# A change to a kernel

A Trainium2 kernel in raw Bass for eight cores. Each change is traced through the code before it is run; then its result is given, and at the end why.

## The inputs

From the reference program:

~~~python
D_MODEL = 2048
BATCH = 32
SEQ = 256
DEPTH = 1
DEC_BATCH = 2
DEC_SEQ = 1024
PAST_LEN = 256
GRID_W = 64
D_SSM = 1024
SSM_CH = 16
SSM_GROUPS = D_SSM // SSM_CH
SSM_STATE = 64
N_HEADS = 8
N_KV_HEADS = 2
HEAD_DIM = 128
Q_PER_KV = N_HEADS // N_KV_HEADS
D_ATTN = N_HEADS * HEAD_DIM
D_KV = N_KV_HEADS * HEAD_DIM
WINDOW = 128
BLOCK = 128
D_FF = 5632
CONV_WIDTH = 3
ROPE_THETA = 10000.0
EPS = 1e-6
NEG_INF = -1e30
IN_COLS = D_SSM + D_ATTN + 2 * D_KV + 2 * D_MODEL
def setup_inputs(seed: int = 0) -> dict:
    key = jax.random.key(seed)
    ks = jax.random.split(key, 32)
    nrm = jax.random.normal
    f32 = jnp.float32
    L = DEPTH
    lam_im_base = math.pi * jnp.arange(SSM_STATE, dtype=f32)
    return {
        'x_prompt': nrm(ks[0], (BATCH, SEQ, D_MODEL), f32),
        'x_sample': nrm(ks[1], (DEC_BATCH, DEC_SEQ, D_MODEL), f32),
        'cache_k': nrm(ks[2], (DEC_BATCH, L, PAST_LEN, N_KV_HEADS, HEAD_DIM), f32),
        'cache_v': nrm(ks[3], (DEC_BATCH, L, PAST_LEN, N_KV_HEADS, HEAD_DIM), f32),
        'state_ssm_re': 0.1 * nrm(ks[4], (DEC_BATCH, L, 2, SSM_GROUPS, SSM_STATE), f32),
        'state_ssm_im': 0.1 * nrm(ks[5], (DEC_BATCH, L, 2, SSM_GROUPS, SSM_STATE), f32),
        'c': nrm(ks[6], (DEC_BATCH, D_MODEL), f32),
        'c_ctx': nrm(ks[7], (D_MODEL,), f32),
        'norm_mix_g': 1.0 + 0.01 * nrm(ks[8], (L, D_MODEL), f32),
        'norm_ffn_g': 1.0 + 0.01 * nrm(ks[9], (L, D_MODEL), f32),
        'w_mod': 0.5 * D_MODEL ** -0.5 * nrm(ks[10], (L, D_MODEL, 6 * D_MODEL), f32),
        'b_mod': 0.01 * nrm(ks[11], (L, 6 * D_MODEL), f32),
        'w_in': D_MODEL ** -0.5 * nrm(ks[12], (L, D_MODEL, IN_COLS), f32),
        'ssm_lambda_re': -0.5 + 0.01 * nrm(ks[13], (L, 2, SSM_GROUPS, SSM_STATE), f32),
        'ssm_lambda_im': lam_im_base + 0.01 * nrm(ks[14], (L, 2, SSM_GROUPS, SSM_STATE), f32),
        'ssm_log_dt': jax.random.uniform(ks[15], (L, 2, SSM_GROUPS), f32,
                                         minval=math.log(1e-3), maxval=math.log(1e-1)),
        'ssm_b_re': (2 * SSM_CH) ** -0.5 * nrm(ks[16], (L, 2, SSM_GROUPS, SSM_STATE, SSM_CH), f32),
        'ssm_b_im': (2 * SSM_CH) ** -0.5 * nrm(ks[17], (L, 2, SSM_GROUPS, SSM_STATE, SSM_CH), f32),
        'ssm_c_re': SSM_STATE ** -0.5 * nrm(ks[18], (L, 2, SSM_GROUPS, SSM_CH, SSM_STATE), f32),
        'ssm_c_im': SSM_STATE ** -0.5 * nrm(ks[19], (L, 2, SSM_GROUPS, SSM_CH, SSM_STATE), f32),
        'ssm_d': nrm(ks[20], (L, D_SSM), f32),
        'w_glu': D_SSM ** -0.5 * nrm(ks[21], (L, D_SSM, D_SSM), f32),
        'attn_sink': 0.5 * nrm(ks[22], (L, N_HEADS), f32),
        'w_ssm_o': D_SSM ** -0.5 * nrm(ks[23], (L, D_SSM, D_MODEL), f32),
        'w_attn_o': D_ATTN ** -0.5 * nrm(ks[24], (L, D_ATTN, D_MODEL), f32),
        'w_out': D_MODEL ** -0.5 * nrm(ks[25], (L, D_MODEL, D_MODEL), f32),
        'w_up': D_MODEL ** -0.5 * nrm(ks[26], (L, D_MODEL, 2 * D_FF), f32),
        'conv_w': CONV_WIDTH ** -0.5 * nrm(ks[27], (L, CONV_WIDTH, 2 * D_FF), f32),
        'conv_b': 0.01 * nrm(ks[28], (L, 2 * D_FF), f32),
        'w_down': D_FF ** -0.5 * nrm(ks[29], (L, D_FF, D_MODEL), f32),
        'final_norm_g': 1.0 + 0.01 * nrm(ks[30], (D_MODEL,), f32),
    }
~~~

## The kernel

This version passes the check below. Parts that the changes do not touch are left out, as marked.

~~~python
import math
import numpy as np
import concourse.bass as bass
import concourse.mybir as mybir
from concourse.bass_utils import run_bass_kernel_spmd
F32 = mybir.dt.float32
BF16 = mybir.dt.bfloat16
ACT = mybir.ActivationFunctionType
ALU = mybir.AluOpType
AX = mybir.AxisListType
NTOK = 1280
NJ = 160
TB = [(0, 480), (480, 480), (960, 320)]
TBF = [(0, 512), (512, 512), (1024, 256)]
D = 2048
DFF = 5632
GC = 8
NG = 64 // GC
SCALE = 128 ** -0.5
EPS = 1e-6
PI = math.pi
IN_SPECS = {
# ... lines 23 to 34 left out
OUT_SPECS = {"yT": (128, 16, NTOK), "kTo": (256, NTOK), "vTo": (256, NTOK), "hfin": (128, 2, 64, 5)}
# ... lines 36 to 42 left out
class Book:
# ... lines 44 to 54 left out
    def done(self, name, *keys, by=1):
        n = self.now[name] = self.now.get(name, 0) + by
        for k in keys:
            self.value[name, k] = n
        return self.sem(name), by
    def at(self, name, key):
        return self.sem(name), self.value.get((name, key), 1 if self.first else None)
class Banks:
    def __init__(self, book, psum, ids):
        self.book = book
        self.psum = psum
        self.ids = ids
        self.n = 0
        self.held = {}
    def take(self, e, name, key):
        i = self.ids[self.n % len(self.ids)]
        self.n += 1
        if i in self.held:
            e.wait_ge(*self.book.at(*self.held[i]))
# ... lines 74 to 79 stand in the diff
def emit(nc, value, place):
    book = Book(nc, value, place)
    done, at = book.done, book.at
    din = {k: nc.dram_tensor(k, list(s), F32, kind="ExternalInput").ap() for k, s in IN_SPECS.items()}
    dout = {k: nc.dram_tensor(k, list(s), F32, kind="ExternalOutput").ap() for k, s in OUT_SPECS.items()}
    def scr(name, shape, dt=F32):
        return nc.dram_tensor(name, list(shape), dt).ap()
# ... lines 87 to 90 left out
    x1_T = scr("x1_T", [2048, NTOK])
    x2_T = scr("x2_T", [2048, NTOK])
    slab_T = scr("slab_T", [2, NG, 128, NSLAB])
    base0 = (nc.sbuf_base + 31) // 32 * 32
    cur = [base0]
    def tile(name, n, dt=F32):
        t = nc.alloc_sbuf_tensor_at(name, [128, n], dt, offset=cur[0]).ap()
        cur[0] += (n * (4 if dt == F32 else 2) + 31) // 32 * 32
        assert cur[0] <= 229344, (name, cur[0])
        return t
    psum = nc.alloc_psum_tensor("psum", [128, 4096], F32).ap()
    psum_b = psum.bitcast(BF16)
    ring = Banks(book, psum, [4, 5, 6, 7])
    wring = Banks(book, psum, [0, 1, 2, 3])
    def bank(i):
        return psum[:, i * 512:(i + 1) * 512]
    def flat(name):
        src = din[name]
        if len(src.shape) == 3:
            return src.rearrange("p a b -> p (a b)")
        if len(src.shape) == 4:
            return src.rearrange("p a b c -> p (a b c)")
        return src
# ... lines 114 to 120 left out
    sgn = const("sgn", "sgn_f")
    ident_b = tile("ident_b", 128, BF16)
    ones_b = tile("ones_b", 128, BF16)
    psw_b = tile("psw_b", 128, BF16)
    scb = tile("scb", 32, BF16)
    modv = tile("modv", 192)
# ... lines 127 to 132 stand in the diff
    BASE = cur[0]
    scv = scb.rearrange("p (k c) -> p k c", c=2)
    modv3 = modv.rearrange("p (c t) -> p c t", t=2)
    a1v = a1.rearrange("p (k t) -> p k t", t=2)
    a2v = a2.rearrange("p (k t) -> p k t", t=2)
    gv = gvec.rearrange("p (a k) -> p a k", a=3)
    sh1 = modv3[:, 0:16, :]
    g1 = modv3[:, 32:48, :]
    sh2 = modv3[:, 48:64, :]
    g2 = modv3[:, 80:96, :]
# ... lines 143 to 146 left out
    def part_a(t):
        return ij(t)[:, :, 0:128]
    def part_b(t):
        return ij(t)[:, :, 128:NJ]
    worder = [("wmod", b) for b in range(16)] + [("wu", b) for b in range(4)]
    fills = []
    nmod = 16
    for i, (nm, b) in enumerate([("wqk", b) for b in range(6)] + [("wgs", b) for b in range(8)] + [("wga", b) for b in range(8)]):
        worder.append((nm, b))
        fills += [(nm, m, ti) for m in (2 * b, 2 * b + 1) for ti in range(3)]
        for _ in range(1 + i % 2 if i < 20 else 1):
            if nmod < 48:
                worder.append(("wmod", nmod))
                fills.append(("wmod", nmod, 0))
                nmod += 1
    assert nmod == 48
    n_mix = len(worder)
    worder += [("wglu", b) for b in range(2)]
    for b in range(4):
        worder += [("wso", b), ("wao", b)]
# ... lines 167 to 174 stand in the diff
    def wsem(nm, b):
        return "w%d" % (windex[nm, b] % NS)
    def pool_weights(e, lo, hi):
        for i in range(lo, hi):
            nm, b = worder[i]
            n = int(np.prod(IN_SPECS[nm][2:]))
            if i >= NS:
# ... lines 182 to 187 stand in the diff
        for who in ("pe", "act", "dve", "sp"):
            e.wait_ge(*at("stage_" + who, p))
    cur[0] = XM
    ssmb_t = tile("ssmb_f", 2048)
    pre = {nm: tile("pre_" + nm, 64) for nm in ("dt", "th", "mg", "c", "s", "inv", "nre", "nim", "fre", "fim", "ta", "tb", "tc")}
    for nm, n in (("pc", 9), ("ps", 9), ("rp", 9), ("rn", 8), ("Rc", 10), ("Rs", 10), ("t1", 16), ("t2", 16)):
        pre[nm] = tile("pre_" + nm, n * 64)
    assert cur[0] <= BASE
    cur[0] = BASE
# ... lines 197 to 199 left out
    for nm, n in (("Pc", 17), ("Ps", 17)):
# ... lines 201 to 215 left out
    cur[0] = BASE
# ... lines 217 to 244 left out
    zt_at = cur[0]
    zt = tile("zt", GC * NJ)
    cur[0] = zt_at
# ... lines 248 to 253 left out
    cur[0] = BASE + 2 * NTOK * 2
# ... lines 255 to 264 left out
    cv3 = const("cv", "cv_b", BF16).rearrange("p (t c) -> p t c", t=2)
    Pq = [tile("Pq%d" % i, NTOK) for i in range(2)]
    Qq = [tile("Qq%d" % i, NTOK) for i in range(2)]
    NP = 3
    pex = [tile("pex%d" % i, 656, BF16) for i in range(NP)]
    pT = [tile("pT%d" % i, 640, BF16) for i in range(NP)]
# ... lines 271 to 283 stand in the diff
    acc = {"a": tile("accA", NTOK), "b": tile("accB", NTOK)}
    edl = {"a": tile("edlA", NJ), "b": tile("edlB", NJ)}
    edr = {"a": tile("edrA", NJ), "b": tile("edrB", NJ)}
# ... lines 287 to 302 stand in the diff
            e.dma_start(out=t, in_=flat(nm)).then_inc(*done("const0", "all", by=16))
        for bi in range(4):
            e.dma_start(out=x3[:, :, bi * 320:(bi + 1) * 320], in_=din["xT"][:, :, bi * 320:(bi + 1) * 320]).then_inc(
                *done("ld_x0%d" % bi, "x", by=16))
            if bi == 1:
                e.dma_start(out=ssmb_t, in_=din["ssmb"][0].rearrange("p a n -> p (a n)")).then_inc(*done("ld_b", 0, by=16))
        for d in range(2):
            e.wait_ge(*at("pre_dve", (d, "end")))
            e.dma_start(out=slab_T[d].rearrange("q p n -> p q n"), in_=PS3).then_inc(*done("st_slab", d, by=16))
            if d == 0:
                e.dma_start(out=ssmb_t, in_=din["ssmb"][1].rearrange("p a n -> p (a n)")).then_inc(*done("ld_b", 1, by=16))
        e.wait_ge(*at("st_slab", 1))
    def pool_consts(e):
        e.dma_start(out=ident_b, in_=din["ident"]).then_inc(*done("const_b", "all", by=16))
        e.dma_start(out=psw_b, in_=din["psw"]).then_inc(*done("const_b", "all", by=16))
    psm = bank(0)
    def pe_mod_a(e, b):
        if b == 0:
            e.wait_ge(*at("scb", "all"))
        e.wait_ge(*at(wsem("wmod", b), ("wmod", b)))
        wv = weights("wmod", b, 16)
        for mi in range(2):
            ci = b * 2 + mi
            for k in range(16):
                mm = e.matmul(psm[:, ci * 2:ci * 2 + 2], lhsT=wv[:, k, mi * 128:(mi + 1) * 128], rhs=scv[:, k, :],
                              start=(k == 0), stop=(k == 15))
        mm.then_inc(*done("pe_lin", ("w", "wmod", b)))
    def pe_norm1(e, bi):
        if bi == 0:
            e.wait_ge(*at("ones", "all"))
        sq3 = sq_t.rearrange("p (k t) -> p k t", k=16)
        ps = ring.take(e, "n1_act", ("rt", bi))
        e.wait_ge(*at("n1_act", ("sq", bi)))
# ... lines 336 to 343 left out
    def act_norm1(e, bi):
# ... lines 345 to 347 left out
        e.activation(out=sq_t.rearrange("p (k t) -> p k t", k=16), in_=x3[:, :, bi * 320:(bi + 1) * 320], func=ACT.Square).then_inc(
            *done("n1_act", ("sq", bi)))
        e.wait_ge(*at("n1_pe", bi))
        if bi >= 1:
            e.wait_ge(*at("n1_dve", ("rstd", bi - 1)))
        e.activation(out=rt_t, in_=ring.of("n1_act", ("rt", bi))[:, :320], func=ACT.Sqrt, scale=1.0 / D, bias=EPS).then_inc(
            *done("n1_act", ("rt", bi)))
    def dve_norm1(e, bi):
        xb = x3[:, :, bi * 320:(bi + 1) * 320]
        e.wait_ge(*at("n1_act", ("rt", bi)))
        if bi >= 1:
            e.wait_ge(*at("n1_dve", ("xn", bi - 1)))
        e.reciprocal(out=rs_t, in_=rt_t).then_inc(*done("n1_dve", ("rstd", bi)))
# ... lines 361 to 380 left out
    def act_apply1(e):
        e.wait_ge(*at("gain", ("A", 1)))
        for k in range(1, 16, 2):
            for ci, part in ((0, part_a), (1, part_b)):
                e.activation(out=part(xm3[:, k, :]), in_=part(x3[:, k, :]), func=ACT.Identity, scale=a1v[:, k, ci:ci + 1],
                             bias=sh1[:, k, ci:ci + 1]).then_inc(*done("xm_act", k))
    def act_pre(e, d):
        S = pre
# ... lines 389 to 403 left out
        S = pre
# ... lines 405 to 478 left out
        for nm, by, sc, of_ in (("L7imS", rp, sg_p, ps_), ("LCreS", rn, sg_p, pc), ("LCim", rn, -1.0, ps_)):
# ... lines 480 to 504 left out
        e.reciprocal(out=S["inv"], in_=S["ta"]).then_inc(*s)
# ... lines 506 to 546 left out
    def pe_fills(e, n):
        for nm, m, ti in next_fills("pe", n):
            if nm == "wmod":
                ps = ring.take(e, "ev_act", (nm, m, ti))
                e.wait_ge(*at(wsem(nm, m), (nm, m)))
                wv = weights(nm, m, 16)
# ... lines 553 to 562 left out
            wv = weights(nm, b, 16)
            ps = ring.take(e, "ev_act", (nm, m, ti))
# ... lines 565 to 570 left out
    def act_fills(e, n):
        for nm, m, ti in next_fills("act", n):
            ps = ring.of("ev_act", (nm, m, ti))
            e.wait_ge(*at("pe_lin", (nm, m, ti)))
            if nm == "wmod":
                for mi in range(2):
                    ci = 2 * m + mi
# ... lines 578 to 584 left out
            if is_v(nm, m):
                to = vT3[:, m - 10, :].rearrange("p (j i) -> p i j", i=8)[:, t0 // NJ:(t0 + n_) // NJ, :]
# ... lines 587 to 589 left out
    def sp_fills(e, n):
        for nm, m, ti in next_fills("sp", n):
# ... lines 592 to 597 left out
            if nm == "wqk":
                if m < 10:
                    e.dma_start(out=qk_T[m * 128:(m + 1) * 128, t0:t0 + n_], in_=stage[i % NSG][:, :n_]).then_inc(*done(st, i, by=16))
                if m >= 8:
                    to = dout["kTo" if m < 10 else "vTo"]
# ... lines 603 to 607 left out
    def pe_u(e, m):
# ... lines 609 to 611 left out
        wv = weights("wu", b, 16)
        for ti, (t0, n_) in enumerate(TB):
            ps = ring.take(e, "ev_act", ("wu", m, ti))
# ... lines 615 to 623 left out
        for ti, (t0, n_) in enumerate(TB):
# ... lines 625 to 632 left out
    def sp_u_back(e, m):
        src = u_T[m * 128:(m + 1) * 128, :].rearrange("(g c) (s j) -> s c g j", g=GC, s=8)
# ... lines 635 to 646 left out
        for nm, t in CONST1:
# ... lines 648 to 720 left out
    def pe_swap(e, w, src, r):
        for q in range(2):
            ps = ring.take(e, "ss_act", ("sw" + w, r, q))
# ... lines 724 to 734 left out
    def pe_turn(e, w, src, r):
        for q in range(2):
            ps = ring.take(e, "ss_act", ("W" + w, r, q))
# ... lines 738 to 749 left out
    def pe_m(e, r):
        for q in range(2):
            ps = ring.take(e, "ss_dve", ("mask", r, q))
# ... lines 753 to 757 left out
    def pe_wu(e, r, t):
# ... lines 759 to 762 left out
        for w, src in (("st", Wst), ("sw", Wsw)):
            ps = wring.take(e, "ss_dve", ("WU" + w, r, t))
# ... lines 765 to 806 left out
    def pe_sel(e, r):
        gc, d = rounds[r]
        ps = ring.take(e, "ss_dve", ("sel", r))
# ... lines 810 to 822 left out
    def pe_y(e, gc, t):
        lo, hi = TRIO[t]
        r = 2 * gc
        ps = ring.take(e, "ss_act", ("y", gc, t))
# ... lines 827 to 850 left out
    def sp_z(e, gc):
        to = z_T[gc * 128:(gc + 1) * 128, :].rearrange("(g c) (i j) -> i c g j", g=GC, i=8)
# ... lines 853 to 990 left out
        for nm, t in (("ropeC", ropeC), ("ropeS", ropeS), ("sink", sink)):
# ... lines 992 to 1022 left out
    def dve_rope_sum(e, h):
# ... lines 1024 to 1026 left out
        if h < 8:
            to = qT3[:, h, :].rearrange("p (j i) -> p i j", i=8)
# ... lines 1029 to 1123 left out
        e.reciprocal(out=stat[t % 6][:, 2:3], in_=stat[t % 6][:, 1:2]).then_inc(*done("at_dve", ("rec", t)))
# ... lines 1125 to 1129 left out
    def dve_oT(e, t):
        h, qt = tiles[t]
        e.wait_ge(*at("at_pe", ("oT", t)))
        to = ij(osrc[:, h, :])[:, :, qt * 16:(qt + 1) * 16].rearrange("p i j -> p j i")
# ... lines 1134 to 1193 left out
    mtiles = [("mrg", m, ti) for m in range(16) for ti in range(3)]
    otiles = [("wout", m, ti) for m in range(16) for ti in range(3)]
    NG_ = len(gtiles)
    def pe_linear(e, nm, nblk, Kc, NB, src_k, evac):
        for b in range(nblk):
            e.wait_ge(*at(wsem(nm, b), (nm, b)))
            wv = weights(nm, b, Kc)
            for mi in range(NB // 128):
                m = b * (NB // 128) + mi
                for ti, (t0, n) in enumerate(TB):
                    ps = ring.take(e, evac, (nm, m, ti))
                    for k in range(Kc):
                        mm = e.matmul(ps[:, :n], lhsT=wv[:, k, mi * 128:(mi + 1) * 128], rhs=src_k(k)[:, t0:t0 + n],
                                      start=(k == 0), stop=(k == Kc - 1))
                    if mi == NB // 128 - 1 and ti == 2:
                        mm.then_inc(*done("pe_lin", (nm, m, ti), ("w", nm, b)))
                    else:
                        mm.then_inc(*done("pe_lin", (nm, m, ti)))
    def pe_merge(e):
        e.wait_ge(*at("ld_z", "all"))
        pe_linear(e, "wglu", 2, 8, 512, lambda k: zsrc[:, k, :], "ev_act")
        e.wait_ge(*at("glu", ("wglu", 7, 2)))
        for b in range(4):
            e.wait_ge(*at(wsem("wso", b), ("wso", b)))
            e.wait_ge(*at(wsem("wao", b), ("wao", b)))
            wS, wA = weights("wso", b, 8), weights("wao", b, 8)
            for mi in range(4):
                m = b * 4 + mi
                for ti, (t0, n) in enumerate(TB):
                    psA = ring.take(e, "ev_dve", ("mrgA", m, ti))
                    psB = ring.take(e, "ev_dve", ("mrgB", m, ti))
# ... lines 1225 to 1227 left out
                    mm.then_inc(*done("pe_lin", ("mrgA", m, ti)))
                    for k in range(8):
                        mm = e.matmul(psB[:, :n], lhsT=wA[:, k, mi * 128:(mi + 1) * 128], rhs=osrc[:, k, t0:t0 + n],
                                      start=(k == 0), stop=(k == 7))
                    if mi == 3 and ti == 2:
                        mm.then_inc(*done("pe_lin", ("mrgB", m, ti), ("w", "wso", b), ("w", "wao", b)))
                    else:
                        mm.then_inc(*done("pe_lin", ("mrgB", m, ti)))
        e.wait_ge(*at("mrg", ("mrg", 15, 2)))
# ... lines 1237 to 1243 stand in the diff
                e.wait_ge(*at("glu", gtiles[i - NST]))
            e.dma_start(out=aux[i % NST][:, :n], in_=z_T[m * 128:(m + 1) * 128, t0:t0 + n]).then_inc(*done(aux_slot(i), i, by=16))
        for j, (nm, m, ti) in enumerate(mtiles):
            t0, n = TB[ti]
            i = NG_ + 2 * j
            for w in range(2):
                if j < 3:
                    e.wait_ge(*at("glu", gtiles[i + w - NST]))
                else:
# ... lines 1253 to 1280 stand in the diff
            e.wait_ge(*at("pe_lin", key))
# ... lines 1282 to 1290 stand in the diff
            nm, m, ti = key
            t0, n = TB[ti]
            e.wait_ge(*at("ev_act", key))
            e.wait_ge(*at(aux_slot(i), i))
            e.tensor_tensor(out=z2src[:, m, t0:t0 + n], in0=stg[i % NST][:, :n], in1=aux[i % NST][:, :n], op=ALU.mult).then_inc(
                *done("glu", key))
        for j in range(len(mtiles) + 1):
            if j < len(mtiles):
                nm, m, ti = mtiles[j]
                t0, n = TB[ti]
                i = NG_ + 2 * j
                if j < 3:
                    e.wait_ge(*at("glu", gtiles[-1]))
                else:
                    e.wait_ge(*at("mrg", mtiles[j - 3]))
                for w, part in enumerate(("mrgA", "mrgB")):
                    e.wait_ge(*at("pe_lin", (part, m, ti)))
                    e.wait_ge(*at(aux_slot(i + w), i + w))
                    e.tensor_tensor(out=stg[(i + w) % NST][:, :n], in0=ring.of("ev_dve", (part, m, ti))[:, :n], in1=aux[(i + w) % NST][:, :n],
                                    op=ALU.mult).then_inc(*done("ev_dve", (part, m, ti)))
            if j >= 1:
                nm, m, ti = mtiles[j - 1]
                t0, n = TB[ti]
                i = NG_ + 2 * (j - 1)
# ... lines 1315 to 1407 stand in the diff
                                          rhs=xm2v[:, k, t0:t0 + n], start=(k == 0), stop=(k == 15))
                    if mi == 1:
                        mm.then_inc(*done("pe_lin", ("up", m, w), ("w", "wup" + w, b)))
                    else:
                        mm.then_inc(*done("pe_lin", ("up", m, w)))
    def act_up(e):
        e.wait_ge(*at("const7", "all"))
        for m in range(44):
            for w, base in (("a", 0), ("b", 2048)):
                cm = m if w == "a" else m + 44
                e.wait_ge(*at("pe_lin", ("up", m, w)))
                if m > 0:
                    e.wait_ge(*at("up_dve", ("act", m - 1)))
                e.activation(out=acc[w], in_=psum[:, base:base + NTOK], func=ACT.Identity, scale=convw[:, 1, cm:cm + 1],
                             bias=convb[:, cm:cm + 1]).then_inc(*done("up_act", ("c", m, w)))
            e.wait_ge(*at("up_dve", ("er", m, "a")))
            e.activation(out=acc["a"], in_=acc["a"], func=ACT.Silu).then_inc(*done("up_act", ("silu", m)))
    def dve_up(e):
        e.wait_ge(*at("const7", "all"))
        for m in range(44):
            for w, base in (("a", 0), ("b", 2048)):
                cm = m if w == "a" else m + 44
                hp = psum[:, base:base + NTOK]
                A = acc[w]
                e.wait_ge(*at("up_act", ("c", m, w)))
                if m > 0:
                    e.wait_ge(*at("up_dve", ("er", m - 1, w)))
                e.scalar_tensor_tensor(out=edl[w][:, 1:NJ], in0=hp[:, 1120:1279], scalar=convw[:, 0, cm:cm + 1], in1=edge[:, 0, 1:NJ],
                                       op0=ALU.mult, op1=ALU.mult).then_inc(*done("up_dve", ("l", m, w)))
                e.scalar_tensor_tensor(out=edr[w][:, 0:NJ - 1], in0=hp[:, 1:NJ], scalar=convw[:, 2, cm:cm + 1], in1=edge[:, 1, 0:NJ - 1],
                                       op0=ALU.mult, op1=ALU.mult).then_inc(*done("up_dve", ("lr", m, w)))
                e.scalar_tensor_tensor(out=A[:, NJ:NTOK], in0=hp[:, 0:NTOK - NJ], scalar=convw[:, 0, cm:cm + 1], in1=A[:, NJ:NTOK],
                                       op0=ALU.mult, op1=ALU.add).then_inc(*done("up_dve", ("ml", m, w)))
                e.wait_ge(*at("up_dve", ("ml", m, w)))
                e.scalar_tensor_tensor(out=A[:, 0:NTOK - NJ], in0=hp[:, NJ:NTOK], scalar=convw[:, 2, cm:cm + 1], in1=A[:, 0:NTOK - NJ],
                                       op0=ALU.mult, op1=ALU.add).then_inc(*done("up_dve", ("r", m, w)))
                e.wait_ge(*at("up_dve", ("r", m, w)))
                e.tensor_tensor(out=A[:, 1:NJ], in0=A[:, 1:NJ], in1=edl[w][:, 1:NJ], op=ALU.add).then_inc(*done("up_dve", ("el", m, w)))
                e.tensor_tensor(out=A[:, 1120:1279], in0=A[:, 1120:1279], in1=edr[w][:, 0:NJ - 1], op=ALU.add).then_inc(
                    *done("up_dve", ("er", m, w)))
# ... lines 1448 to 1512 stand in the diff
    def sp(e):
        sp_start(e)
        step(e, "sp", 0)
        sp_mix(e)
        step(e, "sp", 1)
# ... lines 1518 to 1531 stand in the diff
        pe_mix(e)
        step(e, "pe", 1)
        pe_att(e)
# ... lines 1535 to 1548 stand in the diff
        act_pre(e, 0)
        act_norm1(e, 0)
        act_norm1(e, 1)
        act_pre(e, 1)
        act_norm1(e, 2)
        act_norm1(e, 3)
        act_apply1(e)
        step(e, "act", 0)
        act_mix(e)
        step(e, "act", 1)
# ... lines 1559 to 1571 stand in the diff
        dve_norm1(e, 0)
        dve_norm1(e, 1)
        dve_pre(e, 1)
        dve_norm1(e, 2)
        dve_norm1(e, 3)
        dve_modv_a(e)
        dve_apply1(e)
        step(e, "dve", 0)
        dve_mix(e)
        step(e, "dve", 1)
# ... lines 1582 to 1601 stand in the diff
        block.scalar(act)
        block.vector(dve)
        block.gpsimd(pool)
def build():
    value, place = {}, {}
    emit(bass.Bass("TRN2", target_bir_lowering=False), value, place)
# ... lines 1608 to 1617 left out
def kernel(x_prompt, x_sample, cache_k, cache_v, state_ssm_re, state_ssm_im, c, c_ctx,
# ... lines 1619 to 1664 left out
        bi = bim[d].transpose(1, 0, 2).reshape(64, 1024)
# ... lines 1666 to 1700 left out
    for core in range(8):
# ... lines 1702 to 1717 left out
        edge = np.ones((128, 2, NJ), np.float32)
# ... lines 1719 to 1748 left out
        m.update(bm=bm, mask=mask, edge=edge, ropeC=np.ascontiguousarray(rC[:, tok]), ropeS=np.ascontiguousarray(rS[:, tok]), ckT=ck, cv=cv)
# ... lines 1750 to 1764 left out
    for core in range(8):
# ... lines 1766 to 1779 left out
        for (sidx_, t0) in seqs:
# ... lines 1781 to 1789 left out
~~~

## The check

Each version is built for the chip and then run in the instruction-level simulator with its race detector on. The run must end, and the outputs must be finite and agree with the reference within bounds. A version can fail by a data race, a semaphore race, a deadlock, NaN or inf, wrong values, a read of memory that it has not written, or a refusal by the build. The simulator fills memory that was never written with NaN and refuses most reads of bytes that still belong to an earlier tile. The race detector takes semaphore waits and drains, with what follows from them, as order. Queue order serves between TensorE's matmuls and transposes, except in the row-tile case below; on another engine it does not order a compute instruction's write after an earlier compute instruction's read, whatever the distance. It also counts as data races, when nothing orders them, two engines on one PSUM bank and 32-partition quadrant, reads included; two matmuls from different row tiles of one tiling mode into one bank and quadrant; and two Pool instructions in which different Q7 cores both read or both write the same 16 partitions, the cores being counted from each operand's start partition. A wait on an engine's compute instruction covers its earlier compute instructions. Most reads of SBUF or PSUM bytes last written under another tensor's name are refused, padding included.

## Change 1, to the kernel above

~~~diff
--- before.py
+++ after.py
@@ -74,6 +74,10 @@
         self.held[i] = (name, key)
         self.book.place[name, key] = i
         return self.psum[:, i * 512:(i + 1) * 512]
+    def cleared(self, e, banks):
+        for i in banks:
+            if i in self.held:
+                e.wait_ge(*self.book.at(*self.held[i]))
     def of(self, name, key):
         i = self.book.place.get((name, key), 0)
         return self.psum[:, i * 512:(i + 1) * 512]
@@ -127,6 +131,7 @@
     a1 = tile("a1", 32)
     a2 = tile("a2", 32)
     NS = 4
+    WB = cur[0]
     wbuf = [tile("wbuf%d" % i, 4096, BF16) for i in range(NS)]
     XM = cur[0]
     xm3 = tile("xm", 16 * NTOK, BF16).rearrange("p (k t) -> p k t", k=16)
@@ -167,8 +172,8 @@
     worder += [("wout", b) for b in range(8)]
     for b in range(22):
         worder += [("wupa", b), ("wupb", b)]
-    worder += [("wdown", b) for b in range(32)]
     windex = {w: i for i, w in enumerate(worder)}
+    assert [windex[w] % NS for w in (("wupa", 20), ("wupb", 20), ("wupa", 21), ("wupb", 21))] == [0, 1, 2, 3]
     def weights(nm, b, k):
         n = int(np.prod(IN_SPECS[nm][2:]))
         return wbuf[windex[nm, b] % NS][:, :n].rearrange("p (k n) -> p k n", k=k)
@@ -182,6 +187,17 @@
                 e.wait_ge(*at("pe_lin", ("w",) + worder[i - NS]))
             e.dma_start(out=wbuf[i % NS][:, :n], in_=din[nm][b].rearrange("p k n -> p (k n)")).then_inc(
                 *done("w%d" % (i % NS), (nm, b), by=16))
+    def pool_wdown(e):
+        for b in range(32):
+            if b == 0:
+                e.wait_ge(*at("pe_lin", ("w", "wupa", 20)))
+            if b == 1:
+                e.wait_ge(*at("pe_lin", ("w", "wupb", 20)))
+            if b == 2:
+                e.wait_ge(*at("pe_lin", ("w", "wupa", 21)))
+            if b >= NDS:
+                e.wait_ge(*at("pe_lin", ("w", "wdown", b - NDS)))
+            e.dma_start(out=wd[b % NDS], in_=din["wdown"][b].rearrange("p k n -> p (k n)")).then_inc(*done("wd%d" % (b % NDS), b, by=16))
     def arrive(e, who, p):
         e.drain().then_inc(*done("stage_" + who, p))
     def meet(e, p):
@@ -271,13 +287,27 @@
     stat = [tile("stat%d" % i, 8) for i in range(6)]
     ob = [tile("ob%d" % i, 128, BF16) for i in range(NP)]
     v3 = v_tm.rearrange("p (t c) -> p t c", c=256)
+    END = 229344
     cur[0] = XM
     msrc = tile("msrc", 16 * NTOK, BF16).rearrange("p (k t) -> p k t", k=16)
     cur[0] = BASE + 2 * NTOK * 2 + 2 * 8 * NTOK * 2
     z2src = tile("z2src", 8 * NTOK, BF16).rearrange("p (k t) -> p k t", k=8)
     NST = 6
+    free_at = cur[0]
+    cur[0] = END - 2 * NST * 480 * 4 - 4 * NTOK * 4 - 2 * NTOK * 2
+    sqs = [tile("sqs%d" % i, NTOK) for i in range(2)]
+    rt = tile("rt", NTOK)
+    rs = tile("rs", NTOK)
+    ssq_b = tile("ssq_b", NTOK, BF16)
     stg = [tile("stg%d" % i, 480) for i in range(NST)]
     aux = [tile("aux%d" % i, 480) for i in range(NST)]
+    x1 = []
+    x1_free = []
+    for m in range(16):
+        cur[0] = END - 2 * NST * 480 * 4 - 4 * NTOK * 4 - 2 * NTOK * 2 - (m + 1) * NTOK * 4
+        x1_free.append(cur[0] >= free_at)
+        x1.append(tile("x1_%d" % m, NTOK))
+    assert cur[0] >= BASE
     cur[0] = XM
     xm2v = tile("xm2", 16 * NTOK, BF16).rearrange("p (k t) -> p k t", k=16)
     act3 = tile("act", 44 * NTOK, BF16).rearrange("p (k t) -> p k t", k=44)
@@ -287,16 +317,23 @@
     convw = const("convw", "convw_f").rearrange("p (w c) -> p w c", w=3)
     convb = const("convb", "convb_f")
     edge = const("edge", "edge_f").rearrange("p (w j) -> p w j", w=2)
-    cur[0] = XM
-    dst_ = [tile("dstg%d" % i, 480) for i in range(NST)]
-    daux = [tile("daux%d" % i, 480) for i in range(NST)]
-    def rms_tiles(tag):
-        return [(tile("%s_x%d" % (tag, i), 16 * 320), tile("%s_sq%d" % (tag, i), 16 * 320, BF16),
-                 tile("%s_rt%d" % (tag, i), 320), tile("%s_rs%d" % (tag, i), 320)) for i in range(2)]
-    cur[0] = BASE
-    n2 = rms_tiles("n2")
-    cur[0] = BASE
-    nf = rms_tiles("nf")
+    ffn_end = cur[0]
+    NDS = 3
+    cur[0] = WB
+    wd = [tile("wd%d" % i, 22 * 128, BF16) for i in range(NDS)]
+    row_at = [XM + i * NTOK * 4 for i in range(8)] + [BASE + 44 * NTOK * 2 + i * NTOK * 4 for i in range(4)]
+    row_at += [WB + NDS * 22 * 256 + i * NTOK * 4 for i in range(3)] + [BASE]
+    assert row_at[11] + NTOK * 4 <= END and row_at[14] + NTOK * 4 <= XM
+    x2 = []
+    for m in range(16):
+        cur[0] = row_at[m]
+        x2.append(tile("x2_%d" % m, NTOK))
+    cur[0] = row_at[11] + NTOK * 4
+    fsq = tile("fsq", 480, BF16)
+    cur[0] = BASE + NTOK * 4
+    frt = tile("frt", NTOK)
+    frs = tile("frs", NTOK)
+    fsq_b = tile("fsq_b", NTOK, BF16)
     CONST0 = (("cond", cond_f), ("bmod", bmod), ("gvec", gvec), ("sgn", sgn), ("ssmp", ssmp_t), ("psw", psw_f), ("mmask", mmask))
     def sp_start(e):
         for nm, t in CONST0:
@@ -1237,7 +1274,12 @@
         pe_linear(e, "wout", 8, 16, 256, lambda k: msrc[:, k, :], "ev_dve")
     def aux_slot(i):
         return "ld_x%d" % (i % NST)
+    def sp_x1_load(e, m):
+        e.dma_start(out=x1[m], in_=din["xT"][:, m, :]).then_inc(*done("ld_x1_%d" % m, "x", by=16))
     def sp_merge(e):
+        for m in range(16):
+            if x1_free[m]:
+                sp_x1_load(e, m)
         for i, (nm, m, ti) in enumerate(gtiles):
             t0, n = TB[ti]
             if i >= NST:
@@ -1253,28 +1295,15 @@
                     e.wait_ge(*at("ev_dve", (("mrgA", "mrgB")[w],) + mtiles[j - 3][1:]))
                 e.dma_start(out=aux[(i + w) % NST][:, :n], in_=sg_T[2048 * w + m * 128:2048 * w + (m + 1) * 128, t0:t0 + n]).then_inc(
                     *done(aux_slot(i + w), i + w, by=16))
-        base = NG_ + 2 * len(mtiles)
-        def store(j):
-            nm, m, ti = otiles[j]
-            t0, n = TB[ti]
-            i = base + j
-            e.wait_ge(*at("ev_dve", otiles[j]))
-            e.dma_start(out=x1_T[m * 128:(m + 1) * 128, t0:t0 + n], in_=stg[i % NST][:, :n]).then_inc(*done("st_x%d" % (i % NST), j, by=16))
-        for j, (nm, m, ti) in enumerate(otiles):
-            t0, n = TB[ti]
-            i = base + j
-            if j < NST:
-                jj = len(mtiles) - 3 + j // 2
-                e.wait_ge(*at("ev_dve", (("mrgA", "mrgB")[j % 2],) + mtiles[jj][1:]))
-            else:
-                e.wait_ge(*at("ev_dve", otiles[j - NST]))
-            e.dma_start(out=aux[i % NST][:, :n], in_=din["xT"][:, m, t0:t0 + n]).then_inc(*done(aux_slot(i), i, by=16))
-            if j >= 5:
-                store(j - 5)
-        for j in range(len(otiles) - 5, len(otiles)):
-            store(j)
-        for j in range(len(otiles) - NST, len(otiles)):
-            e.wait_ge(*at("st_x%d" % ((base + j) % NST), j))
+        e.wait_ge(*at("pe_lin", ("mrgB", 15, 2)))
+        for m in range(16):
+            if not x1_free[m]:
+                sp_x1_load(e, m)
+        for nm, t in (("convw", convw), ("convb", convb), ("edge", edge)):
+            e.dma_start(out=t, in_=din[nm]).then_inc(*done("const7", "all", by=16))
+        for m in range(16):
+            e.wait_ge(*at("ev_dve", ("wout", m, 2)))
+            e.dma_start(out=x1_T[m * 128:(m + 1) * 128, :], in_=x1[m]).then_inc(*done("st_x1", "all", by=16))
     def act_merge(e):
         for i, key in enumerate(gtiles):
             n = TB[key[2]][1]
@@ -1282,9 +1311,18 @@
             if i >= NST:
                 e.wait_ge(*at("glu", gtiles[i - NST]))
             e.activation(out=stg[i % NST][:, :n], in_=ring.of("ev_act", key)[:, :n], func=ACT.Sigmoid).then_inc(*done("ev_act", key))
+        for m in range(16):
+            for t0, n, ti in ([(0, NTOK, 2)] if m < 15 else [(t0, n, ti) for ti, (t0, n) in enumerate(TB)]):
+                e.wait_ge(*at("ev_dve", ("wout", m, ti)))
+                if m == 0:
+                    e.wait_ge(*at("mrg", mtiles[-1]))
+                if m >= 2:
+                    e.wait_ge(*at("n2_dve", ("ssq", m - 1)))
+                e.activation(out=sqs[1 if m == 0 else 0][:, t0:t0 + n], in_=x1[m][:, t0:t0 + n], func=ACT.Square).then_inc(
+                    *done("n2_act", ("sq", m, ti)))
     def gated(e, to, ps, gate, x, m, t0, n, key):
         for ci, part in ((0, part_a), (1, part_b)):
-            e.scalar_tensor_tensor(out=part(to[:, :n]), in0=part(ps[:, :n]), scalar=gate[:, m, ci:ci + 1], in1=part(x[:, :n]),
+            e.scalar_tensor_tensor(out=part(to), in0=part(ps[:, :n]), scalar=gate[:, m, ci:ci + 1], in1=part(x),
                                    op0=ALU.mult, op1=ALU.add).then_inc(*done("ev_dve", key))
     def dve_merge(e):
         for i, key in enumerate(gtiles):
@@ -1315,93 +1353,77 @@
                 e.wait_ge(*at("ev_dve", ("mrgB", m, ti)))
                 e.tensor_tensor(out=msrc[:, m, t0:t0 + n], in0=stg[i % NST][:, :n], in1=stg[(i + 1) % NST][:, :n], op=ALU.add).then_inc(
                     *done("mrg", mtiles[j - 1]))
-        base = NG_ + 2 * len(mtiles)
-        for j, key in enumerate(otiles):
-            nm, m, ti = key
-            t0, n = TB[ti]
-            i = base + j
-            if j >= NST:
-                e.wait_ge(*at("st_x%d" % (i % NST), j - NST))
-            else:
-                e.wait_ge(*at("mrg", mtiles[len(mtiles) - 3 + j // 2]))
-            e.wait_ge(*at("pe_lin", key))
-            e.wait_ge(*at(aux_slot(i), i))
-            gated(e, stg[i % NST], ring.of("ev_dve", key), g1, aux[i % NST], m, t0, n, key)
-    def sp_norm_loads(e, tag, sets, src, used):
-        for bi in range(4):
-            if bi >= 2:
-                for name, key in used(bi - 2):
-                    e.wait_ge(*at(name, key))
-            e.dma_start(out=sets[bi % 2][0].rearrange("p (k t) -> p k t", k=16), in_=src[:, :, bi * 320:(bi + 1) * 320]).then_inc(
-                *done("%s_ld%d" % (tag, bi % 2), bi, by=16))
-    def pe_norm(e, tag, sets):
-        for bi in range(4):
-            sq3 = sets[bi % 2][1].rearrange("p (k t) -> p k t", k=16)
-            ps = ring.take(e, tag + "_act", ("rt", bi))
-            e.wait_ge(*at(tag + "_act", ("sq", bi)))
-            for k in range(16):
-                mm = e.matmul(ps[:, :320], lhsT=ones_b, rhs=sq3[:, k, :], start=(k == 0), stop=(k == 15))
-            mm.then_inc(*done(tag + "_pe", bi))
-    def act_norm(e, tag, sets, out):
-        for bi in range(4):
-            x, sq, rt, rs = sets[bi % 2]
-            x_ = x.rearrange("p (k t) -> p k t", k=16)
-            e.wait_ge(*at("%s_ld%d" % (tag, bi % 2), bi))
-            if bi >= 2:
-                e.wait_ge(*at(tag + "_pe", bi - 2))
-            e.activation(out=sq, in_=x, func=ACT.Square).then_inc(*done(tag + "_act", ("sq", bi)))
-            e.wait_ge(*at(tag + "_pe", bi))
-            if bi >= 2:
-                e.wait_ge(*at(tag + "_dve", ("rstd", bi - 2)))
-            e.activation(out=rt, in_=ring.of(tag + "_act", ("rt", bi))[:, :320], func=ACT.Sqrt, scale=1.0 / D, bias=EPS).then_inc(
-                *done(tag + "_act", ("rt", bi)))
-            e.wait_ge(*at(tag + "_dve", ("xn", bi)))
-            for k in range(1, 16, 2):
-                out(e, x_[:, k, :], k, bi)
-    def dve_norm(e, tag, sets, out):
-        for bi in range(4):
-            x, sq, rt, rs = sets[bi % 2]
-            x_ = x.rearrange("p (k t) -> p k t", k=16)
-            e.wait_ge(*at(tag + "_act", ("rt", bi)))
-            e.reciprocal(out=rs, in_=rt).then_inc(*done(tag + "_dve", ("rstd", bi)))
-            e.wait_ge(*at(tag + "_dve", ("rstd", bi)))
-            e.tensor_tensor(out=x_, in0=x_, in1=rs.unsqueeze(1).broadcast_to([128, 16, 320]), op=ALU.mult).then_inc(
-                *done(tag + "_dve", ("xn", bi)))
-            e.wait_ge(*at(tag + "_dve", ("xn", bi)))
-            for k in range(0, 16, 2):
-                out(e, x_[:, k, :], k, bi)
-    def norm_used(tag):
-        return lambda bi: ((tag + "_act", ("out", bi)), (tag + "_dve", ("out", bi)))
-    def act_out2(e, x, k, bi):
-        to = xm2v[:, k, bi * 320:(bi + 1) * 320]
-        for ci, part in ((0, part_a), (1, part_b)):
-            e.activation(out=part(to), in_=part(x), func=ACT.Identity, scale=a2v[:, k, ci:ci + 1], bias=sh2[:, k, ci:ci + 1]).then_inc(
-                *done("n2_act", ("out", bi)))
-    def dve_out2(e, x, k, bi):
-        to = xm2v[:, k, bi * 320:(bi + 1) * 320]
-        for ci, part in ((0, part_a), (1, part_b)):
-            e.tensor_scalar(out=part(to), in0=part(x), scalar1=a2v[:, k, ci:ci + 1], scalar2=sh2[:, k, ci:ci + 1], op0=ALU.mult,
-                            op1=ALU.add).then_inc(*done("n2_dve", ("out", bi)))
-    def act_outf(e, x, k, bi):
-        e.activation(out=x, in_=x, func=ACT.Identity, scale=gv[:, 2, k:k + 1]).then_inc(*done("nf_act", ("out", bi)))
-    def dve_outf(e, x, k, bi):
-        e.tensor_scalar(out=x, in0=x, scalar1=gv[:, 2, k:k + 1], scalar2=None, op0=ALU.mult).then_inc(*done("nf_dve", ("out", bi)))
-    def sp_up(e):
-        for nm, t in (("convw", convw), ("convb", convb), ("edge", edge)):
-            e.dma_start(out=t, in_=din[nm]).then_inc(*done("const7", "all", by=16))
-        e.wait_ge(*at("const7", "all"))
+        for m in range(16):
+            e.wait_ge(*at("ld_x1_%d" % m, "x"))
+            for ti, (t0, n) in enumerate(TB):
+                key = ("wout", m, ti)
+                e.wait_ge(*at("pe_lin", key))
+                gated(e, x1[m][:, t0:t0 + n], ring.of("ev_dve", key), g1, x1[m][:, t0:t0 + n], m, t0, n, key)
+                if ti == 0 and m >= 2:
+                    dve_ssq(e, m - 1)
+        for ti, (t0, n) in enumerate(TB):
+            e.wait_ge(*at("n2_act", ("sq", 15, ti)))
+            e.tensor_tensor(out=ssq_b[:, t0:t0 + n], in0=sqs[1][:, t0:t0 + n], in1=sqs[0][:, t0:t0 + n], op=ALU.add).then_inc(
+                *done("n2_dve", ("ssq", 15, ti)))
+    def dve_ssq(e, m):
+        e.wait_ge(*at("n2_act", ("sq", m, 2)))
+        if m >= 2:
+            e.wait_ge(*at("n2_dve", ("ssq", m - 1)))
+        e.tensor_tensor(out=sqs[1], in0=sqs[1], in1=sqs[0], op=ALU.add).then_inc(*done("n2_dve", ("ssq", m)))
+    def pe_norm2(e):
+        for ti, (t0, n) in enumerate(TB):
+            ps = ring.take(e, "n2_act", ("rt", ti))
+            e.wait_ge(*at("n2_dve", ("ssq", 15, ti)))
+            e.matmul(ps[:, :n], lhsT=ones_b, rhs=ssq_b[:, t0:t0 + n], start=True, stop=True).then_inc(*done("n2_pe", ti))
+    def act_norm2(e):
+        for ti, (t0, n) in enumerate(TB):
+            e.wait_ge(*at("n2_pe", ti))
+            e.activation(out=rt[:, t0:t0 + n], in_=ring.of("n2_act", ("rt", ti))[:, :n], func=ACT.Sqrt, scale=1.0 / D, bias=EPS).then_inc(
+                *done("n2_act", ("rt", ti)))
+        for k in range(16):
+            if k % 4 < 3:
+                e.wait_ge(*at("n2_dve", ("xn", k)))
+                for ci, part in ((0, part_a), (1, part_b)):
+                    e.activation(out=part(xm2v[:, k, :]), in_=part(x1[k]), func=ACT.Identity, scale=a2v[:, k, ci:ci + 1],
+                                 bias=sh2[:, k, ci:ci + 1]).then_inc(*done("n2_act", ("out", k)))
+    def dve_norm2(e):
+        for ti, (t0, n) in enumerate(TB):
+            e.wait_ge(*at("n2_act", ("rt", ti)))
+            e.reciprocal(out=rs[:, t0:t0 + n], in_=rt[:, t0:t0 + n]).then_inc(*done("n2_dve", ("rstd", ti)))
+        e.wait_ge(*at("n2_dve", ("rstd", 2)))
+        e.wait_ge(*at("st_x1", "all"))
+        for k in range(16):
+            e.tensor_tensor(out=x1[k], in0=x1[k], in1=rs, op=ALU.mult).then_inc(*done("n2_dve", ("xn", k)))
+            if k % 4 == 3:
+                e.wait_ge(*at("n2_dve", ("xn", k)))
+                for ci, part in ((0, part_a), (1, part_b)):
+                    e.tensor_scalar(out=part(xm2v[:, k, :]), in0=part(x1[k]), scalar1=a2v[:, k, ci:ci + 1], scalar2=sh2[:, k, ci:ci + 1],
+                                    op0=ALU.mult, op1=ALU.add).then_inc(*done("n2_dve", ("out", k)))
     def pe_up(e):
+        ring.cleared(e, (0, 1, 2, 4, 5, 6))
+        e.wait_ge(*at(wsem("wupa", 0), ("wupa", 0)))
+        e.wait_ge(*at(wsem("wupb", 0), ("wupb", 0)))
+        wv = {"a": weights("wupa", 0, 16), "b": weights("wupb", 0, 16)}
+        for k in range(16):
+            e.wait_ge(*at("n2_dve" if k % 4 == 3 else "n2_act", ("out", k)))
+            for w, base in (("a", 0), ("b", 2048)):
+                for ti, (t0, n) in enumerate(TBF):
+                    mm = e.matmul(psum[:, base + t0:base + t0 + n], lhsT=wv[w][:, k, 0:128], rhs=xm2v[:, k, t0:t0 + n],
+                                  start=(k == 0), stop=(k == 15))
+                if k == 15:
+                    mm.then_inc(*done("pe_lin", ("up", 0, w)))
         for b in range(22):
             e.wait_ge(*at(wsem("wupa", b), ("wupa", b)))
             wv = {"a": weights("wupa", b, 16), "b": weights("wupb", b, 16)}
             for mi in range(2):
                 m = b * 2 + mi
+                if m == 0:
+                    continue
                 for w, base in (("a", 0), ("b", 2048)):
                     if w == "b" and mi == 0:
                         e.wait_ge(*at(wsem("wupb", b), ("wupb", b)))
-                    if m > 0:
-                        e.wait_ge(*at("up_act", ("c", m - 1, w)))
-                        e.wait_ge(*at("up_dve", ("r", m - 1, w)))
+                    e.wait_ge(*at("up_act", ("c", m - 1, w)))
+                    e.wait_ge(*at("up_dve", ("r", m - 1, w)))
                     for ti, (t0, n) in enumerate(TBF):
                         for k in range(16):
                             mm = e.matmul(psum[:, base + t0:base + t0 + n], lhsT=wv[w][:, k, mi * 128:(mi + 1) * 128],
@@ -1448,65 +1470,86 @@
             e.wait_ge(*at("up_dve", ("er", m, "b")))
             e.wait_ge(*at("up_act", ("silu", m)))
             e.tensor_tensor(out=act3[:, m, :], in0=acc["a"], in1=acc["b"], op=ALU.mult).then_inc(*done("up_dve", ("act", m)))
-    dtiles = [("wdown", m, ti) for m in range(16) for ti in range(3)]
+    dring = Banks(book, psum, [3, 0, 1, 2, 4])
+    for i in (0, 1, 2):
+        dring.held[i] = ("up_dve", ("r", 43, "a"))
+    dring.held[4] = ("up_dve", ("r", 43, "b"))
+    def sums(ti):
+        return bank(5 + ti)[:, :TB[ti][1]]
     def sp_down(e):
-        def store(j):
-            nm, m, ti = dtiles[j]
-            t0, n = TB[ti]
-            e.wait_ge(*at("ev_dve", dtiles[j]))
-            e.dma_start(out=x2_T[m * 128:(m + 1) * 128, t0:t0 + n], in_=dst_[j % NST][:, :n]).then_inc(*done("st_y%d" % (j % NST), j, by=16))
-        for j, (nm, m, ti) in enumerate(dtiles):
-            t0, n = TB[ti]
-            if j >= NST:
-                e.wait_ge(*at("ev_dve", dtiles[j - NST]))
-            e.dma_start(out=daux[j % NST][:, :n], in_=x1_T[m * 128:(m + 1) * 128, t0:t0 + n]).then_inc(*done("ld_y%d" % (j % NST), j, by=16))
-            if j >= 5:
-                store(j - 5)
-        for j in range(len(dtiles) - 5, len(dtiles)):
-            store(j)
-        for j in range(len(dtiles) - NST, len(dtiles)):
-            e.wait_ge(*at("st_y%d" % (j % NST), j))
+        for m in range(16):
+            if m == 0:
+                e.wait_ge(*at("pe_lin", ("up", 43, "b")))
+            if m == 8:
+                e.wait_ge(*at("up_dve", ("act", 43)))
+            if m == 15:
+                e.wait_ge(*at("pe_lin", ("w", "wdown", 30)))
+            e.dma_start(out=x2[m], in_=x1_T[m * 128:(m + 1) * 128, :]).then_inc(*done("ld_x2_%d" % m, "x", by=16))
+        for m in range(16):
+            e.wait_ge(*at("nf_dve", ("out", m)))
+            e.dma_start(out=dout["yT"][:, m, :], in_=x2[m]).then_inc(*done("out_y", "all", by=16))
+        e.wait_ge(*at("out_y", "all"))
     def pe_down(e):
         for m in range(16):
-            banks = [ring.take(e, "ev_dve", ("wdown", m, ti)) for ti in range(3)]
+            banks = [dring.take(e, "ev_dve", ("wdown", m, ti)) for ti in range(3)]
             for half in range(2):
                 b = 2 * m + half
-                e.wait_ge(*at(wsem("wdown", b), ("wdown", b)))
-                wv = weights("wdown", b, 22)
+                e.wait_ge(*at("wd%d" % (b % NDS), b))
+                if m == 0:
+                    e.wait_ge(*at("up_dve", ("act", 21 if half == 0 else 43)))
+                wv = wd[b % NDS].rearrange("p (k n) -> p k n", k=22)
                 for ti, (t0, n) in enumerate(TB):
                     for k in range(22):
                         mm = e.matmul(banks[ti][:, :n], lhsT=wv[:, k, :], rhs=act3[:, half * 22 + k, t0:t0 + n],
                                       start=(half == 0 and k == 0), stop=(half == 1 and k == 21))
+                    if half == 0 and ti == 2:
+                        mm.then_inc(*done("pe_lin", ("w", "wdown", b)))
                     if half == 1 and ti < 2:
                         mm.then_inc(*done("pe_lin", ("wdown", m, ti)))
-                    elif ti == 2:
+                    elif half == 1:
                         mm.then_inc(*done("pe_lin", ("wdown", m, ti), ("w", "wdown", b)))
+    def act_down(e):
+        for m in range(16):
+            for ti, (t0, n) in enumerate(TB):
+                e.wait_ge(*at("ev_dve", ("wdown", m, ti)))
+                if m > 0 or ti > 0:
+                    e.wait_ge(*at("nf_dve", ("ssq", m, ti - 1) if ti > 0 else ("ssq", m - 1, 2)))
+                e.activation(out=fsq[:, :n], in_=x2[m][:, t0:t0 + n], func=ACT.Square).then_inc(*done("nf_act", ("sq", m, ti)))
+    def dve_fsq(e, m, ti):
+        t0, n = TB[ti]
+        e.wait_ge(*at("nf_act", ("sq", m, ti)))
+        if m == 0:
+            e.tensor_copy(out=sums(ti), in_=fsq[:, :n]).then_inc(*done("nf_dve", ("ssq", m, ti)))
+            return
+        e.wait_ge(*at("nf_dve", ("ssq", m - 1, ti)))
+        e.tensor_tensor(out=sums(ti) if m < 15 else fsq_b[:, t0:t0 + n], in0=sums(ti), in1=fsq[:, :n], op=ALU.add).then_inc(
+            *done("nf_dve", ("ssq", m, ti)))
     def dve_down(e):
-        for j, key in enumerate(dtiles):
-            nm, m, ti = key
-            t0, n = TB[ti]
-            e.wait_ge(*at("pe_lin", key))
-            e.wait_ge(*at("ld_y%d" % (j % NST), j))
-            if j >= NST:
-                e.wait_ge(*at("st_y%d" % (j % NST), j - NST))
-            gated(e, dst_[j % NST], ring.of("ev_dve", key), g2, daux[j % NST], m, t0, n, key)
-    def sp_final(e):
-        x2v = x2_T.rearrange("(k p) t -> p k t", p=128)
-        def store(bi):
-            for name, key in norm_used("nf")(bi):
-                e.wait_ge(*at(name, key))
-            e.dma_start(out=dout["yT"][:, :, bi * 320:(bi + 1) * 320], in_=nf[bi % 2][0].rearrange("p (k t) -> p k t", k=16)).then_inc(
-                *done("out_y%d" % (bi % 2), bi, by=16))
-        for bi in range(4):
-            if bi >= 2:
-                store(bi - 2)
-                e.wait_ge(*at("out_y%d" % (bi % 2), bi - 2))
-            e.dma_start(out=nf[bi % 2][0].rearrange("p (k t) -> p k t", k=16), in_=x2v[:, :, bi * 320:(bi + 1) * 320]).then_inc(
-                *done("nf_ld%d" % (bi % 2), bi, by=16))
-        store(2)
-        store(3)
-        e.wait_ge(*at("out_y0", 2))
-        e.wait_ge(*at("out_y1", 3))
+        for m in range(16):
+            e.wait_ge(*at("ld_x2_%d" % m, "x"))
+            for ti, (t0, n) in enumerate(TB):
+                key = ("wdown", m, ti)
+                e.wait_ge(*at("pe_lin", key))
+                gated(e, x2[m][:, t0:t0 + n], dring.of("ev_dve", key), g2, x2[m][:, t0:t0 + n], m, t0, n, key)
+                dve_fsq(e, m, ti)
+    def pe_final(e):
+        for ti, (t0, n) in enumerate(TB):
+            ps = dring.take(e, "nf_act", ("rt", ti))
+            e.wait_ge(*at("nf_dve", ("ssq", 15, ti)))
+            e.matmul(ps[:, :n], lhsT=ones_b, rhs=fsq_b[:, t0:t0 + n], start=True, stop=True).then_inc(*done("nf_pe", ti))
+    def act_final(e):
+        for ti, (t0, n) in enumerate(TB):
+            e.wait_ge(*at("nf_pe", ti))
+            e.activation(out=frt[:, t0:t0 + n], in_=dring.of("nf_act", ("rt", ti))[:, :n], func=ACT.Sqrt, scale=1.0 / D, bias=EPS).then_inc(
+                *done("nf_act", ("rt", ti)))
+    def dve_final(e):
+        for ti, (t0, n) in enumerate(TB):
+            e.wait_ge(*at("nf_act", ("rt", ti)))
+            e.reciprocal(out=frs[:, t0:t0 + n], in_=frt[:, t0:t0 + n]).then_inc(*done("nf_dve", ("rstd", ti)))
+        e.wait_ge(*at("nf_dve", ("rstd", 2)))
+        for m in range(16):
+            e.scalar_tensor_tensor(out=x2[m], in0=x2[m], scalar=gv[:, 2, m:m + 1], in1=frs, op0=ALU.mult, op1=ALU.mult).then_inc(
+                *done("nf_dve", ("out", m)))
     def step(e, who, p):
         arrive(e, who, p)
         meet(e, p)
@@ -1518,14 +1561,7 @@
         sp_att(e)
         step(e, "sp", 2)
         sp_merge(e)
-        step(e, "sp", 3)
-        sp_norm_loads(e, "n2", n2, x1_T.rearrange("(k p) t -> p k t", p=128), norm_used("n2"))
-        step(e, "sp", 4)
-        sp_up(e)
-        step(e, "sp", 5)
         sp_down(e)
-        step(e, "sp", 6)
-        sp_final(e)
     def pe(e):
         pe_start(e)
         arrive(e, "pe", 0)
@@ -1535,14 +1571,10 @@
         step(e, "pe", 2)
         ring.ids = list(range(8))
         pe_merge(e)
-        step(e, "pe", 3)
-        pe_norm(e, "n2", n2)
-        step(e, "pe", 4)
+        pe_norm2(e)
         pe_up(e)
-        step(e, "pe", 5)
         pe_down(e)
-        step(e, "pe", 6)
-        pe_norm(e, "nf", nf)
+        pe_final(e)
     def act(e):
         e.wait_ge(*at("const0", "all"))
         e.activation(out=scb, in_=cond_f, func=ACT.Silu).then_inc(*done("scb", "all"))
@@ -1559,13 +1591,10 @@
         act_att(e)
         step(e, "act", 2)
         act_merge(e)
-        step(e, "act", 3)
-        act_norm(e, "n2", n2, act_out2)
-        step(e, "act", 4)
+        act_norm2(e)
         act_up(e)
-        step(e, "act", 5)
-        step(e, "act", 6)
-        act_norm(e, "nf", nf, act_outf)
+        act_down(e)
+        act_final(e)
     def dve(e):
         e.memset(ones_b, 1.0).then_inc(*done("ones", "all"))
         dve_pre(e, 0)
@@ -1582,20 +1611,17 @@
         dve_att(e)
         step(e, "dve", 2)
         dve_merge(e)
-        step(e, "dve", 3)
-        dve_norm(e, "n2", n2, dve_out2)
-        step(e, "dve", 4)
+        dve_norm2(e)
         dve_up(e)
-        step(e, "dve", 5)
         dve_down(e)
-        step(e, "dve", 6)
-        dve_norm(e, "nf", nf, dve_outf)
+        dve_final(e)
     def pool(e):
         pool_consts(e)
         pool_weights(e, 0, n_mix + NS)
         meet(e, 1)
         pool_att(e)
         pool_weights(e, n_mix + NS, len(worder))
+        pool_wdown(e)
     with nc.Block() as block:
         block.sync(sp)
         block.tensor(pe)
~~~

### Trace

**1. Hunks in order.**
- `cleared` waits on the holders of listed banks.
- `WB` marks the start of the four 8192-byte `wbuf` slots, and XM = WB + 32768.
- `wdown` leaves `worder`; an assert pins blocks 20 and 21 of wupa/wupb to slots 0..3.
- `pool_wdown` uses semaphores wd0..wd2.
- Tiles: `sqs`, `rt`, `rs`, `ssq_b`, `stg`, `aux`, `x1[16]` near END; `wd`, `x2[16]`, `fsq`, `frt`, `frs`, `fsq_b`.
- Merge: `x1` is loaded whole, updated in place and stored to `x1_T`; squares are summed on the fly.
- Norm2, up, down and final are rewritten; stages 3 to 6 vanish.

**2. Layout of the merge tiles.** The stg/aux block is 12·1920 = 23040 bytes. `4 * NTOK * 4` = 20480 covers sqs, rt and rs (5120 each). `2 * NTOK * 2` = 5120 is reserved where `ssq_b` needs 2560. So the start is 229344−48640 = 180704; sqs 180704–190944, rt to 196064, rs to 201184, ssq_b to 203744, stg to 215264, aux to 226784. That fits. `x1[m]` is at 180704−(m+1)·5120, so x1[15] starts at 98784. `assert cur[0] >= BASE` runs after x1[15], when cur is 103904; with BASE = XM + 40960 or so it is weak, but BASE's value is needed next.

**3. Where BASE lies.** xm3 takes 40960 bytes, and `assert cur[0] <= BASE` follows the ssmb/pre tiles in XM. BASE is `cur[0]` after lines 127–132. act3 takes 112640 from BASE; `row_at[11] + NTOK*4` = BASE+112640+20480 = BASE+133120 ≤ 229344 gives BASE ≤ 96224, and fsq (960) follows. The convw/convb/edge tiles also have to follow act3, acc (10240), edl/edr (2560). This layout passed formerly for everything but the rows. Base0, constants and modv (768) put BASE near 80–90 KB. x1[15] at 98784 is then above BASE.

**4. Do x1 loads hit live merge operands?** zsrc/osrc occupy regions from BASE: `free_at = BASE + 5120 + 40960 + 20480` = BASE+66560, after z2src. `x1_free` requires `cur[0] >= free_at`, so early loads lie above z2src. Late ones wait `("mrgB", 15, 2)`, after the PE's last read of zsrc, osrc and z2src. zsrc was read earlier on PE. z2src's writer, DVE glu, is ordered: the PE waits `("wglu",7,2)`. z2src's PE reads precede mrgB 15,2 on the same queue. msrc is at XM, below BASE. Does sp hold a wait for the loads into zsrc and osrc (DVE's oT writes)? Stage 2 is passed. ld_z is waited by PE. Closed.

Early x1 loads and the attention tiles: step 2 drains each of pe, act, dve, sp. Pool's attention work (`pool_att`) does not take part in `meet`'s list, but its lines are unseen and the old merge had the same reliance with stg/aux at different addresses; what it loads for the scores and values would be consumed by engines that drained.

**5. Up tiles against merge tiles.** act3 runs BASE..BASE+112640; acc, edl/edr, convw (3·88·4 = 1056), convb 352, edge 2·160·4 = 1280 follow, up to about BASE+128128. x1 rows occupy 98784..180704. act_up first writes acc at BASE+112640, over x1 rows. Act waits `("up",0,w)`; PE's block 0 ends after all `("out",k)` for k=0..15, on n2_act or n2_dve, so all x1 reads by ACT and DVE are done. The st_x1 DMA reads were waited by DVE before xn. Act3 writes and edl writes follow up_act. Closed. But const loads: sp loads convw, convb, edge after mrgB 15,2, before x1 is finished. Their address is BASE + 112640+12800 = BASE+125440 to BASE+128128. If BASE ≥ 55264, this is ≥ 180704, outside x1, but inside sqs/rt/rs/ssq_b/stg/aux.

With BASE in 80–90 KB, it is 205–218 KB: the stg region (203744–215264) or aux (215264–226784). Are stg and aux dead at mrgB 15,2? That wait means PE finished; DVE still reads aux and stg for the last mrg tiles. Next comes the order on SP: the late x1 loads do not wait on DVE. So the exact BASE and order decide.

**6. Which stg/aux slots remain live?** `NG_` is 8·3 = 24, i = 24+2j, j=47: slots (118,119)%6 = 4,5; j=46: 2,3; j=45: 0,1. After mrgB(15,2), DVE may still do the mult of j=47 (reading aux 4,5, writing stg 4,5), and the add for j=46 and 47 (stg 2..5). PE's `ring.take` over 8 banks waits the holder from 8 takes (four tiles) earlier, so DVE may lag: j=44..47 can all be live, i.e. all six slots. So const7's address must miss stg and aux, or lie in a hole.

The hole is above aux: 226784–229344 (2560 bytes).

**7. Size BASE more closely.** Constraint from the build: BASE+133120+960 ≤ 229344, so BASE ≤ 95264. `row_at[14] + 5120 <= XM`: WB+16896+15360 = 32256 ≤ 32768, fine. `row_at[0..7]` spans XM+40960, so it needs to end at BASE; assumed.

A floor on BASE: wbuf 32768 + XM 40960 = 73728, plus constants: modv 768, scb 64, ident/ones/psw 768, a1/a2 256, bmod, gvec, cond_f, sgn, psw_f, mmask and the SBUF base.

These persistent names sum to 768+64+768+256 = 1856, and gvec (3·16·4 = 192) is used at the end as `gv`, giving 2048 without any base or bmod. `row_at` uses BASE as the start of act3, which follows xm2 at XM, so BASE = XM+40960. Hence BASE ≥ 75776.

So the const7 tiles end at BASE+128128 ≥ 203904, above stg[0]'s start 203744, and with BASE ≤ 95264 they begin no later than 220704, below aux's end 226784. For every BASE the build allows, part of convw/convb/edge lies on stg or aux. This corrects step 6's holes: neither serves, since the region cannot reach 226784 and cannot end below 203744.

**8. Is that write ordered?** SP's `e.wait_ge(*at("pe_lin", ("mrgB", 15, 2)))` precedes `for nm, t in (("convw", convw), ...): e.dma_start(...)`. What does it cover? PE's take for j=47 waits holders four tiles back, ev_dve of j=43. SP itself waited `ev_dve` of j=44 before the aux load for j=47. DVE's multiplies for j=45, 46, 47 (stg and aux slots 0,1 / 2,3 / 4,5) and the adds for j=43..47 follow those and no wait of SP reaches them. The late x1 loads between carry no wait either. Further, where the region touches aux, the aux loads for j=45..47 are still uncollected by SP, and the DMA page of the Trainium skill says two DMAs on the same queue are not ordered in their writes. In the old code `sp_up` loaded const7 only after stage 4, and that meet went with this change.

If only the first 160 bytes of stg[0] are hit (smallest BASE), j=45 still writes and reads them: `out=stg[(i + w) % NST][:, :n]`. Nothing orders it with the DMA. Finding: a data race.

**9. Norm2 squares.** m=0 goes to sqs[1], m=1 to sqs[0]; DVE adds m=1 during m=2. ACT's m=2 waits ssq 1. The final square of m=15 by parts waits ssq 14, done at DVE's m=15, ti=0. No cycle: DVE's ssq 14 waits sq 14, which waits wout 14. The ACT write of sqs[1] waits the last mrg; sqs does not overlap stg. Closed by those waits.

**10. Up, block 0.** `cleared` waits banks 0,1,2,4,5,6, held by n2_act rt or ev_dve. Column 2048 is bank 4; TBF 512 pieces fit one bank each. The six groups interleave over k but in different banks, so `start` clears nothing foreign. `out` waits per k close xm2v; `msrc` under it is dead because ssq 15 follows every wout.

**11. Down.** wd[0] 5632 bytes and wd[1] to 11264 overlie wbuf0/1; wd[2] 11264–16896 reaches wbuf2 (to 24576). Waits on wupa 20, wupb 20, wupa 21 match slots 0,1,2. wd[1] also overlaps wbuf0, covered by b==0 on the same queue. x2[12..14] reach wbuf2/3; SP waited up 43 b. x2[15] at BASE waits wdown 30, past act3's first half on PE. x2[8..11] over acc and consts wait act 43. The x1_T reads follow `st_x1`, waited by DVE, then reached through PE.

**12. Final.** The PSUM sums lie in banks 5..7, written by tensor_copy in fp32; bank 5 and 6 were read by DVE itself and by ACT before `r`. One PSUM input per instruction. frt at BASE+5120 overlies act3, written after nf_pe. dring's bank 3 has no holder, but it was last used by norm or wout evacuations, ordered through earlier chains.

**13. Weighing.** The unsynchronised const7 load over stg/aux stands on every schedule as an unordered pair, since order is judged from waits, not from time. Other changed waits hold up. The expected failure is a data race during the merge; the remaining doubt is the unseen tile lines that fix BASE.

Verdict before the run: it fails with a data race (chance of passing: 14 in 100).

### Result

The version failed with a data race.

~~~text
RaceCondition: Single-core race (core 0)
WRITE(convw_f_210) without proper synchronization with prior op READ(aux2_182) which is DVE instruction #1456, but this WRITE is only synchronized with DVE instructions through #1451. The current op is SDMA packets on HWDGE queue of SP (qSPDynamicHW) engines 0,1,2,3,4,5,6,7,8,9,10,11,12,13,14,15 (#494 on engine 0).
Prior Instruction I-23202 : DVE TensorTensor out=[dt.float32@stg2_176_set:[[480, 128], [1, 480]]] in=[dt.float32@psum_set+2048:[[4096, 128], [1, 480]], dt.float32@aux2_182_set:[[480, 128], [1, 480]]] op=AluOpType.mult  update:S[ev_dve]++1
Current Instruction I-1064 :  SP DMACopy out=[dt.float32@convw_f_210_set:[[264, 128], [1, 264]]] in=[dt.float32@convw_set:[[264, 128], [1, 264]]] queue=qSPDynamicHW mode=Copy oob_is_err=True cce_op=AluOpType.bypass single_packet=False ant_dge_precooked=True  update:S[const7]+=16
~~~

## Trying a fix

Step 8 found this: `convw_f_210` is the const7 DMA target, and `aux2_182`, read by DVE #1456, belongs to a last merge multiply. SP's order reaches only #1451. The DMA needs the last `mrg` add, which covers both multiplies and adds.

~~~diff
--- before.py
+++ after.py
@@ -1300,4 +1300,5 @@
             if not x1_free[m]:
                 sp_x1_load(e, m)
+        e.wait_ge(*at("mrg", mtiles[-1]))
         for nm, t in (("convw", convw), ("convb", convb), ("edge", edge)):
             e.dma_start(out=t, in_=din[nm]).then_inc(*done("const7", "all", by=16))
~~~

The last `mrg` add follows every DVE access to `stg` and `aux`, and DVE had waited for each aux load, so both hazards close. All aux loads are already issued and the merge needs no late `x1` row, so no cycle arises. The three loads share one wait. The overlay waits of up and down look complete, but neither had been shown clean by the failed run; that is the remaining risk. Chance of passing: 86 in 100.

The patched version passed the check.

The pass confirms that the added wait closes the reported race and that this check finds no second fault; the patched version was not run on a chip. The patch cures the fault and keeps the whole change. It gives up the overlap of the three constant loads with DVE's last merge work, and waits for `stg` adds besides the `aux` reads.

## Why change 1 failed

The check's rule decides: a write needs a wait that covers another engine's earlier read, and a wait on TensorE covers no later DVE work. Before the change these loads stood in `sp_up`, behind `step(e, "sp", 4)`. A chip could be harmed (not run): the Trainium skill's page "Trainium Architecture — The Big Picture" calls unsynchronised access to the same memory a real hazard, and an early constant load would replace gate values.

The trace in hindsight. The verdict was right. Step 8 decided it, with step 7's proof that the constants overlap `stg` or `aux` for every BASE the build allows.

Step 5 is false in "act_up first writes acc at BASE+112640, over x1 rows": with step 7's floor of 75776 that address is at least 188416, above x1's end at 180704.

Steps 3 and 5 guessed BASE at "80–90 KB". `aux2` spans 219104 to 221024 and `convw` takes 1056 bytes from BASE+125440, so their overlap puts BASE above 92608. The guess did not affect the finding, and the result settles step 13's doubt about BASE.

Step 4's closing on `pool_att` rested on left-out lines. The trace named no second fault, and the patched version showed none.

To carry over. When a change moves a load ahead of a removed all-engine meeting, add up the bytes it lands on and check that its new waits cover every earlier read and write of those bytes, not just the work of the engine that feeds their last reader.
